# A change to a kernel

A Trainium2 kernel in Tile. Each change is traced through the code before it is run; then its result is given, and at the end why.

## The inputs

From the reference program:

~~~python
D_MODEL = 1024
BATCH = 1
SEQ = 2048
DEPTH = 2
D_MIX = D_MODEL
DN_HEADS = 4
DN_DK = 128
DN_DV = 128
DN_CONV = 4
DN_CHUNK = 64
DN_WIDTH = DN_HEADS * DN_DV
DN_KEY_WIDTH = DN_HEADS * DN_DK
GLA_HEADS = 4
GLA_DK = 64
GLA_DV = 128
GLA_GATE_RANK = 16
GLA_TAU = 16.0
GLA_CHUNK = 16
GLA_WIDTH = GLA_HEADS * GLA_DV
GLA_KEY_WIDTH = GLA_HEADS * GLA_DK
IN_SIZES = (DN_KEY_WIDTH, DN_KEY_WIDTH, DN_WIDTH,
            DN_WIDTH,
            DN_HEADS, DN_HEADS,
            GLA_KEY_WIDTH, GLA_KEY_WIDTH, GLA_WIDTH,
            GLA_WIDTH,
            GLA_GATE_RANK)
D_IN_PROJ = 3 * 512 + 512 + 4 + 4 + 256 + 256 + 512 + 512 + 16
DEEPNORM_ALPHA = (2.0 * DEPTH) ** 0.25
DEEPNORM_BETA = (8.0 * DEPTH) ** -0.25
NORM_EPS = 1e-6
kernel_name = "hymba_style_gdn_gla_deepnorm"
_drawn_inputs = setup_inputs
def setup_inputs(seed: int = 0) -> dict:
    key = jax.random.key(seed)
    ks = jax.random.split(key, 12)
    f32 = jnp.float32
    x = jax.random.normal(ks[0], (BATCH, SEQ, D_MODEL), f32)
    col_scale = jnp.concatenate([
        jnp.ones((2 * DN_KEY_WIDTH,), f32),
        jnp.full((DN_WIDTH,), DEEPNORM_BETA, f32),
        jnp.ones((DN_WIDTH + 2 * DN_HEADS + 2 * GLA_KEY_WIDTH,), f32),
        jnp.full((GLA_WIDTH,), DEEPNORM_BETA, f32),
        jnp.ones((GLA_WIDTH + GLA_GATE_RANK,), f32)])
    w_in = jax.random.normal(ks[1], (DEPTH, D_MODEL, D_IN_PROJ), f32) * (D_MODEL ** -0.5) * col_scale
    conv_w = jax.random.normal(ks[2], (DEPTH, DN_CONV, DN_KEY_WIDTH * 2 + DN_WIDTH), f32) * (DN_CONV ** -0.5)
    dn_a_log = jnp.log(jax.random.uniform(ks[3], (DEPTH, DN_HEADS), f32, 1.0, 16.0))
    dt = jnp.exp(jax.random.uniform(ks[4], (DEPTH, DN_HEADS), f32, math.log(1e-3), math.log(1e-1)))
    dn_dt_bias = dt + jnp.log(-jnp.expm1(-dt))
    gla_gate_w2 = jax.random.normal(ks[5], (DEPTH, GLA_GATE_RANK, GLA_KEY_WIDTH), f32) * (GLA_GATE_RANK ** -0.5)
    gla_gate_b = 0.1 * jax.random.normal(ks[6], (DEPTH, GLA_KEY_WIDTH), f32)
    dn_norm_g = 1.0 + 0.02 * jax.random.normal(ks[7], (DEPTH, DN_DV), f32)
    gla_norm_g = 1.0 + 0.02 * jax.random.normal(ks[8], (DEPTH, GLA_DV), f32)
    w_out = jax.random.normal(ks[9], (DEPTH, D_MIX, D_MODEL), f32) * (D_MIX ** -0.5) * DEEPNORM_BETA
    ln_g = 1.0 + 0.02 * jax.random.normal(ks[10], (DEPTH, D_MODEL), f32)
    ln_b = 0.02 * jax.random.normal(ks[11], (DEPTH, D_MODEL), f32)
    return {"x": x, "w_in": w_in, "conv_w": conv_w, "dn_a_log": dn_a_log,
            "dn_dt_bias": dn_dt_bias, "gla_gate_w2": gla_gate_w2, "gla_gate_b": gla_gate_b,
            "dn_norm_g": dn_norm_g, "gla_norm_g": gla_norm_g, "w_out": w_out,
            "ln_g": ln_g, "ln_b": ln_b}
def setup_inputs(seed=0):
    import zlib
    import numpy as np
    out = dict(_drawn_inputs(seed))
    spreads = {}
    factors = {'gla_gate_b': 5.837, 'dn_norm_g': 8.0, 'gla_norm_g': 8.0}
    for name, (base, spread) in spreads.items():
        noise = np.random.default_rng([zlib.crc32(name.encode()), seed]).standard_normal(out[name].shape)
        drawn = base * np.exp(spread * noise) if base else spread * noise
        out[name] = __import__('jax').numpy.asarray(drawn.astype(out[name].dtype))
    for name, factor in factors.items():
        out[name] = (out[name] * factor).astype(out[name].dtype)
    return out
~~~

## The kernel

This version passes the check below.

~~~python
import math
from contextlib import ExitStack
from functools import partial
import concourse.bass as bass
import concourse.tile as tile
from concourse import mybir
from concourse._compat import with_exitstack
F32 = mybir.dt.float32
F32R = mybir.dt.float32r
U8 = mybir.dt.uint8
AF = mybir.ActivationFunctionType
ALU = mybir.AluOpType
AX = mybir.AxisListType
PSUM = bass.MemoryType.PSUM
DRAM = bass.MemoryType.DRAM
P = 128
D = 1024
KT = D // P
BLK = 512
NC = BLK // P
HALF = 1024
NB = HALF // BLK
NCH = HALF // P
EPS = 1e-6
TAU = 16.0
Q0, K0, V0, Z0, B0, GQ0, GK0, GV0, GZ0, GR0 = 0, 512, 1024, 1536, 2048, 2056, 2312, 2568, 3080, 3592
SLOTS = {"xt": 4, "wh": 3, "wl": 3, "wr": 2, "oT": 10, "kT": 3, "kd": 3, "dec": 2, "U": 2, "Nn": 2, "lf": 2, "g4": 4,
         "qT": 2, "vb": 2, "raw": 2, "y": 3, "o": 2, "cc": 4, "ncc": 2, "sk": 2, "rk": 4, "sqq": 2, "ssd": 2, "rsd": 2,
         "ssq": 2, "rs": 2, "edec": 2, "bst": 2, "bmv": 2, "rst": 2, "nb": 2, "U32": 2}
BANKS = {"pj": 2, "tr": 3, "ch": 2, "mg": 1}
LEVELS_BLOCK = (64, 32, 16)
LEVELS_MASK = (8, 4, 2, 1)
@with_exitstack
def hymba_trunk(ctx: ExitStack, tc, x, w_in, conv_w, dn_a_log, dn_dt_bias, gla_gate_w2, gla_gate_b,
                dn_norm_g, gla_norm_g, w_out, ln_g, ln_b, out):
    nc = tc.nc
    depth = w_in.shape[0]
    seq = x.shape[1]
    n_half = seq // HALF
    alpha = (2.0 * 2) ** 0.25
    cp = ctx.enter_context(tc.tile_pool(name="cp", bufs=1))
    sb = ctx.enter_context(tc.tile_pool(name="sb", bufs=2))
    ps = ctx.enter_context(tc.tile_pool(name="ps", bufs=2, space=PSUM))
    dr = ctx.enter_context(tc.tile_pool(name="dr", bufs=2, space=DRAM))
    uid = [0]
    def T(shape, tag, dt=F32):
        uid[0] += 1
        return sb.tile(shape, dt, tag=tag, name=f"{tag}_{uid[0]}", bufs=SLOTS.get(tag, 1))
    def PS(shape, tag):
        uid[0] += 1
        return ps.tile(shape, F32, tag=tag, name=f"{tag}_{uid[0]}", bufs=BANKS[tag])
    def C(shape, name, dt=F32):
        return cp.tile(shape, dt, tag=name, name=name)
    def small(w, tag):
        return T([P, w], tag)
    ident = C([P, P], "ident")
    tri = C([P, P], "tri")
    strict = C([P, P], "strict")
    ones = C([P, P], "ones")
    nc.gpsimd.memset(ones, 1.0)
    nc.gpsimd.affine_select(out=ident, in_=ones, pattern=[[1, P]], base=0, channel_multiplier=-1,
                            compare_op=ALU.is_equal, fill=0.0)
    nc.gpsimd.affine_select(out=tri, in_=ones, pattern=[[1, P]], base=0, channel_multiplier=-1,
                            compare_op=ALU.is_ge, fill=0.0)
    nc.gpsimd.affine_select(out=strict, in_=ones, pattern=[[-1, P]], base=0, channel_multiplier=1,
                            compare_op=ALU.is_gt, fill=0.0)
    mhalf = C([P, 8], "mhalf")
    nc.gpsimd.memset(mhalf, -0.5)
    phalf = C([P, 8], "phalf")
    nc.gpsimd.memset(phalf, 0.5)
    m0 = C([P, 32], "m0")
    for r in range(0, P, 32):
        nc.gpsimd.tensor_copy(m0[r:r + 32], ident[r:r + 32, r:r + 32])
        nc.gpsimd.memset(m0[r:r + 16, 16:32], 1.0)
    lmask = {}
    for s in LEVELS_MASK:
        n = 64 // s
        t1 = T([P, 64], "tmp")
        nc.gpsimd.affine_select(out=t1.rearrange("p (n s) -> p n s", s=s),
                                in_=ones[:, 0:64].rearrange("p (n s) -> p n s", s=s),
                                pattern=[[-2 * s, n], [0, s]], base=0, channel_multiplier=1,
                                compare_op=ALU.is_ge, fill=0.0)
        nc.gpsimd.affine_select(out=t1.rearrange("p (n s) -> p n s", s=s),
                                in_=t1.rearrange("p (n s) -> p n s", s=s),
                                pattern=[[2 * s, n], [0, s]], base=s - 1, channel_multiplier=-1,
                                compare_op=ALU.is_ge, fill=0.0)
        m = C([P, 16], f"lm{s}", U8)
        for r in range(0, P, 32):
            nc.gpsimd.tensor_copy(m[r:r + 32], t1[r:r + 32, r // 2:r // 2 + 16])
        lmask[s] = m
    oh8 = C([P, 8], "oh8")
    nc.gpsimd.affine_select(out=oh8, in_=ones[:, 0:8], pattern=[[-16, 8]], base=0, channel_multiplier=1,
                            compare_op=ALU.is_ge, fill=0.0)
    nc.gpsimd.affine_select(out=oh8, in_=oh8, pattern=[[16, 8]], base=15, channel_multiplier=-1,
                            compare_op=ALU.is_ge, fill=0.0)
    bd4 = C([P, 4], "bd4")
    nc.gpsimd.affine_select(out=bd4, in_=ones[:, 0:4], pattern=[[-32, 4]], base=0, channel_multiplier=1,
                            compare_op=ALU.is_ge, fill=0.0)
    nc.gpsimd.affine_select(out=bd4, in_=bd4, pattern=[[32, 4]], base=31, channel_multiplier=-1,
                            compare_op=ALU.is_ge, fill=0.0)
    tinit = C([P, 4, 32], "tinit")
    nc.gpsimd.memset(tinit, 0.0)
    for r in range(4):
        nc.vector.tensor_copy(tinit[:, r, :].rearrange("p (g r) -> p g r", r=4)[:, :, r], oh8)
    halo = C([P, 12, 3], "halo")
    qpad = [C([P, NC, 2, 64], f"qpad{i}") for i in range(2)]
    for t in qpad:
        nc.gpsimd.memset(t, 0.0)
    cw = C([P, 48], "cw")
    cwh = C([P, 48], "cwh")
    gd = C([P, 1], "gd")
    gg = C([P, 1], "gg")
    w2b = C([50, 256], "w2b", F32R)
    part = C([50, 2], "part")
    nc.gpsimd.affine_select(out=part[:, 0:1], in_=ones[0:50, 0:1], pattern=[[0, 1]], base=32, channel_multiplier=-1,
                            compare_op=ALU.is_ge, fill=0.0)
    nc.gpsimd.affine_select(out=part[:, 1:2], in_=ones[0:50, 0:1], pattern=[[0, 1]], base=-33, channel_multiplier=1,
                            compare_op=ALU.is_ge, fill=0.0)
    dtb = C([P, 4], "dtb")
    nega = C([P, 4], "nega")
    def bc(ap, n):
        return ap.unsqueeze(2).to_broadcast([ap.shape[0], ap.shape[1], n])
    def load_w(src, n_k, width_parts, k0=0):
        raw = T([P, n_k, sum(w for _, w in width_parts)], "wr")
        o = 0
        for c0, w in width_parts:
            nc.sync.dma_start(raw[:, :, o:o + w],
                              src[k0 * P:(k0 + n_k) * P, c0:c0 + w].rearrange("(k p) c -> p k c", p=P))
            o += w
        hi = T([P, n_k, o], "wh", F32R)
        nc.scalar.copy(hi, raw)
        lo = T([P, n_k, o], "wl", F32R)
        nc.vector.tensor_tensor(out=lo, in0=raw, in1=hi.bitcast(F32), op=ALU.subtract)
        return hi, lo
    def load_group(l, c0):
        return load_w(w_in[l], KT, [(c0, P)])
    later, anchor, tables = [], [], []
    def issue_after(ins, prev):
        tc.add_manual_dep(ins.ins, prev.ins.name,
                          mybir.DependencyInfo(mybir.DependencyClass.NoSync, mybir.DependencyReason.DATA),
                          reason="order")
    def run_later():
        while later:
            later.pop(0)()
    def proj_group(w, xtb):
        hi, lo = w
        xh, xl = xtb
        acc = PS([P, BLK], "pj")
        for k in range(KT):
            nc.tensor.matmul(acc, hi[:, k, :], xh[:, k, :], start=(k == 0), stop=False)
            nc.tensor.matmul(acc, hi[:, k, :], xl[:, k, :], start=False, stop=False)
        for k in range(KT):
            nc.tensor.matmul(acc, lo[:, k, :], xh[:, k, :], start=False, stop=(k == KT - 1))
        return acc
    def load_row(src, t):
        row = T([P, D], "g4")
        nc.sync.dma_start(row, src[t:t + P, :])
        return row
    def prep_xt(rows):
        hi = T([P, KT, BLK], "xt", F32R)
        lo = T([P, KT, BLK], "xt", F32R)
        for c in range(NC):
            row = rows[c]
            for kk in range(0, KT, 4):
                pt = PS([P, 4, P], "tr")
                for j in range(4):
                    nc.tensor.transpose(pt[:, j, :], row[:, (kk + j) * P:(kk + j + 1) * P], ident)
                h = hi[:, kk:kk + 4, c * P:(c + 1) * P]
                nc.scalar.copy(h, pt)
                nc.vector.tensor_tensor(out=lo[:, kk:kk + 4, c * P:(c + 1) * P], in0=pt,
                                        in1=h.bitcast(F32), op=ALU.subtract)
        return hi, lo
    def layer_params(l):
        nc.gpsimd.memset(halo, 0.0)
        cwr = T([48, P], "Tb")
        nc.sync.dma_start(cwr, conv_w[l].rearrange("k (g p) -> (k g) p", p=P))
        pt = PS([P, 48], "tr")
        nc.tensor.transpose(pt, cwr, ident[:48, :48])
        nc.vector.tensor_copy(cw, pt)
        nc.vector.tensor_scalar(out=cwh, in0=cw, scalar1=0.5, scalar2=None, op0=ALU.mult)
        nc.sync.dma_start(gd, dn_norm_g[l].rearrange("(p o) -> p o", o=1))
        nc.sync.dma_start(gg, gla_norm_g[l].rearrange("(p o) -> p o", o=1))
        raw = T([50, 256], "Y")
        w2, bias = gla_gate_w2[l], gla_gate_b[l].rearrange("(o e) -> o e", o=1)
        for r, w in ((0, w2), (16, bias), (17, w2), (33, bias), (34, w2)):
            nc.sync.dma_start(raw[r:r + w.shape[0], :], w)
        nc.scalar.copy(w2b, raw)
        nc.vector.tensor_tensor(out=raw, in0=raw, in1=w2b.bitcast(F32), op=ALU.subtract)
        nc.vector.tensor_scalar(out=raw, in0=raw, scalar1=part[:, 1:2], scalar2=None, op0=ALU.mult)
        nc.vector.scalar_tensor_tensor(out=w2b, in0=w2b.bitcast(F32), scalar=part[:, 0:1], in1=raw, op0=ALU.mult,
                                       op1=ALU.add)
        nc.sync.dma_start(dtb, dn_dt_bias[l].partition_broadcast(P))
        nc.sync.dma_start(nega, dn_a_log[l].partition_broadcast(P))
        nc.scalar.activation(nega, nega, AF.Exp)
        nc.vector.tensor_scalar(out=nega, in0=nega, scalar1=-1.0, scalar2=None, op0=ALU.mult)
    def load_v(l, p, with_small, between=lambda: None):
        parts = [(GV0 + 256 * p, 256)]
        if with_small:
            parts += [(GR0, 16), (B0, 8)]
        ws = []
        for k0, n in (((0, 3), (3, 3), (6, 2)) if with_small else ((0, 4), (4, 4))):
            h, lo = load_w(w_in[l], n, parts, k0)
            between()
            ws += [(h[:, i, :], lo[:, i, :]) for i in range(n)]
        return ws
    def proj_v(ws, xtb, b, sm):
        wd = ws[0][0].shape[-1]
        v = T([P, NC, 256], "g4")
        xh, xl = xtb
        for c in range(NC):
            acc = PS([P, BLK], "pj")[:, 0:wd]
            cs = slice(c * P, (c + 1) * P)
            for k in range(KT):
                nc.tensor.matmul(acc, xh[:, k, cs], ws[k][0], start=(k == 0), stop=False)
                nc.tensor.matmul(acc, xh[:, k, cs], ws[k][1], start=False, stop=False)
            for k in range(KT):
                nc.tensor.matmul(acc, xl[:, k, cs], ws[k][0], start=False, stop=(k == KT - 1))
            nc.scalar.copy(v[:, c, :], acc[:, 0:256])
            if wd > 256:
                nc.scalar.copy(sm[:, b * NC + c, 34:58], acc[:, 256:280])
        return v
    def dn_gates(sm):
        W = NCH * 4
        v3 = lambda t: t.rearrange("p (c h) -> p c h", h=4)
        beta = small(W, "beta")
        tables.append(tc.keep_in_program_order(nc.scalar.preload_act_table_set("natural_log_exp_and_others")))
        issue_after(nc.scalar.activation(v3(beta), sm[:, :, 50:54], AF.Exp, scale=-1.0), tables[-1])
        nc.vector.tensor_scalar(out=beta, in0=beta, scalar1=1.0, scalar2=None, op0=ALU.add)
        nc.vector.reciprocal(beta, beta)
        g = small(W, "g")
        nc.vector.tensor_tensor(out=v3(g), in0=sm[:, :, 54:58],
                                in1=dtb.unsqueeze(1).to_broadcast([P, NCH, 4]), op=ALU.add)
        e = small(W, "ge")
        nc.scalar.activation(e, g, AF.Abs)
        nc.scalar.activation(e, e, AF.Exp, scale=-1.0)
        nc.scalar.activation(e, e, AF.Ln, bias=1.0)
        nc.vector.scalar_tensor_tensor(out=g, in0=g, scalar=0.0, in1=e, op0=ALU.max, op1=ALU.add)
        nc.vector.tensor_tensor(out=v3(g), in0=v3(g), in1=nega.unsqueeze(1).to_broadcast([P, NCH, 4]),
                                op=ALU.mult)
        pg = PS([P, 3, W], "ch")
        nc.tensor.matmul(pg[:, 0, :], tri, g, start=True, stop=True)
        nc.tensor.matmul(pg[:, 1, :], strict, g, start=True, stop=True)
        nc.tensor.matmul(pg[:, 2, :], ones, g, start=True, stop=True)
        eg = T([P, 4, W], "eg")
        nc.scalar.activation(eg[:, 0:3, :], pg, AF.Exp)
        nc.vector.tensor_scalar(out=eg[:, 3, :], in0=eg[:, 0, :], scalar1=-1.0, scalar2=None, op0=ALU.mult)
        ngc = small(W, "gc")
        nc.vector.tensor_scalar(out=ngc, in0=pg[:, 0, :], scalar1=-1.0, scalar2=None, op0=ALU.mult)
        pr = PS([W, P], "ch")
        nc.tensor.matmul(pr, g, tri, start=True, stop=True)
        row = T([W, P], "Tb")
        nc.vector.tensor_copy(row, pr)
        grow = dr.tile([NCH, 4, P], F32, tag="gr", name=f"gr_{uid[0]}", bufs=2)
        nc.sync.dma_start(grow.rearrange("c h t -> (c h) t"), row)
        return (beta, eg), (ngc, grow)
    def dn_decay(cums, n, decd):
        ngc, grow = cums
        h, b = divmod(n, NB)
        d = T([P, NC, P], "dec")
        nc.sync.dma_start(d, grow[b * NC:(b + 1) * NC, h, :].unsqueeze(0).to_broadcast([P, NC, P]))
        nc.gpsimd.affine_select(out=d, in_=d, pattern=[[0, NC], [1, P]], base=0, channel_multiplier=-1,
                                compare_op=ALU.is_ge, fill=-1e30)
        for c in range(NC):
            i = (b * NC + c) * 4 + h
            r = nc.scalar.activation(d[:, c, :], d[:, c, :], AF.Exp, bias=ngc[:, i:i + 1])
            if n == 0 and c == 0:
                issue_after(r, anchor[-1])
        nc.sync.dma_start(decd[n].rearrange("p (c t) -> p c t", c=NC), d)
    def gla_split(sm):
        hi, lo, gr = sm[:, :, 0:16], sm[:, :, 17:33], sm[:, :, 34:50]
        nc.scalar.copy(hi.bitcast(F32R), gr)
        nc.vector.tensor_tensor(out=lo, in0=gr, in1=hi, op=ALU.subtract)
        nc.vector.tensor_copy(gr, hi)
    def gla_gates(sm, p, b):
        pt = PS([50, NC, P], "tr")
        for c in range(NC):
            nc.tensor.transpose(pt[:, c, :], sm[:, b * NC + c, 0:50], ident)
        grT = T([50, BLK], "y", F32R)
        nc.vector.tensor_copy(grT, pt.rearrange("p c t -> p (c t)"))
        pz = PS([P, BLK], "tr")
        nc.tensor.matmul(pz, w2b[:, p * P:(p + 1) * P], grT, start=True, stop=True)
        a = T([P, 515], "raw")[:, 0:BLK]
        nc.scalar.activation(a, pz, AF.Abs)
        issue_after(nc.scalar.activation(a, a, AF.Exp, scale=-1.0), tables[-1])
        nc.scalar.activation(a, a, AF.Ln, bias=1.0)
        nc.vector.scalar_tensor_tensor(out=a, in0=pz, scalar=0.0, in1=a, op0=ALU.min, op1=ALU.subtract)
        B = T([P, BLK], "lf")
        for c in range(NC):
            cs = slice(c * P, (c + 1) * P)
            nc.vector.tensor_tensor_scan(out=B[:, cs], data0=ones, data1=a[:, cs], initial=0.0,
                                         op0=ALU.mult, op1=ALU.add)
        return B
    def finish_head(o, gain):
        pt = PS([P, NC, P], "ch")
        for c in range(NC):
            tc.keep_in_program_order(nc.tensor.transpose(pt[:, c, :], o[:, c, :], ident))
        oT = T([P, BLK], "oT")
        nc.scalar.activation(oT, pt.rearrange("p c t -> p (c t)"), AF.Copy, scale=gain)
        return oT
    def gla_qk(pq, pk):
        qT = T([P, BLK], "qT")
        kT = T([P, BLK], "kT")
        nc.scalar.activation(qT, pq, AF.Copy, scale=0.125)
        nc.scalar.copy(kT, pk)
        return qT, kT
    def gla_block(p, qk, B, v, S):
        it = 1.0 / TAU
        qT, kT = qk
        B3 = B.rearrange("p (c t) -> p c t", c=NC)
        QE = T([P, BLK], "vb")
        EB = T([P, BLK], "y")
        anchor.append(nc.scalar.activation(EB, B, AF.Exp, scale=it))
        nc.vector.tensor_tensor(out=QE, in0=qT, in1=EB, op=ALU.mult)
        edec = small(NC, "edec")
        nc.vector.tensor_copy(edec, EB.rearrange("p (c t) -> p c t", c=NC)[:, :, P - 1])
        A = T([P, NC, 2, P], "g4")
        nc.gpsimd.memset(A, 0.0)
        banks = [PS([P, BLK], "tr") for _ in range(2)]
        d32 = [t[:, 0:256].rearrange("p (k c i) -> p k c i", k=2, c=NC) for t in banks]
        d64 = [t[0:64, 256:512].rearrange("p (c i) -> p c i", c=NC) for t in banks]
        for c in range(NC):
            for h in range(2):
                for j in range(0, P, 32):
                    r, cs = slice(64 * h, 64 * h + 64), slice(c * P + j, c * P + j + 32)
                    nc.tensor.matmul(d32[h][j:j + 32, 0, c, :], kT[r, cs], qT[r, cs], start=True, stop=True)
        def level(s):
            n = BLK // (2 * s)
            w = T([P, 515], "raw")[:, 0:BLK]
            w3 = w.rearrange("p (n t) -> p n t", n=n)
            Bn = B.rearrange("p (n t) -> p n t", n=n)
            nc.vector.tensor_tensor(out=w3, in0=Bn, in1=Bn[:, :, s - 1:s].to_broadcast([P, n, 2 * s]),
                                    op=ALU.subtract)
            nc.scalar.activation(w3[:, :, 0:s], w3[:, :, 0:s], AF.Exp, scale=-it)
            nc.scalar.activation(w3[:, :, s:], w3[:, :, s:], AF.Exp, scale=it)
            lv = T([P, BLK], "y")
            l3 = lv.rearrange("p (n t) -> p n t", n=n)
            nc.vector.tensor_tensor(out=l3[:, :, 0:s], in0=w3[:, :, 0:s],
                                    in1=kT.rearrange("p (n t) -> p n t", n=n)[:, :, 0:s], op=ALU.mult)
            nc.vector.tensor_tensor(out=l3[:, :, s:], in0=w3[:, :, s:],
                                    in1=qT.rearrange("p (n t) -> p n t", n=n)[:, :, s:], op=ALU.mult)
            return lv
        for s in LEVELS_BLOCK:
            lv = level(s)
            for c in range(NC):
                for h in range(2):
                    r = slice(64 * h, 64 * h + 64)
                    for j in range(0, P, 2 * s):
                        dst = (d64[h][:, c, :] if s == 64 else d32[h][j:j + s, 1, c, :] if s == 32
                               else d32[h][j:j + s, 0, c, s:])
                        nc.tensor.matmul(dst, lv[r, c * P + j:c * P + j + s], lv[r, c * P + j + s:c * P + j + 2 * s],
                                         start=True, stop=True)
        run_later()
        Ad = T([P, NC, 2, 32], "Y")
        for h in range(2):
            nc.scalar.copy(A[0:64, :, h, 64:128], d64[h])
            for j in (0, 64):
                nc.scalar.copy(A[j:j + 32, :, h, j + 32:j + 64], d32[h][j:j + 32, 1])
            nc.vector.tensor_tensor(out=Ad[:, :, h, :], in0=d32[h][:, 0], in1=m0.unsqueeze(1).to_broadcast([P, NC, 32]),
                                    op=ALU.mult)
        for s in LEVELS_MASK:
            n = BLK // (2 * s)
            q3 = qT.rearrange("p (n t) -> p n t", n=n)[:, :, s:]
            Bn = B.rearrange("p (n t) -> p n t", n=n)
            w = T([P, 515], "raw")[:, 0:BLK]
            if s > 1:
                w3 = w.rearrange("p (n t) -> p n t", n=n)
                nc.vector.tensor_tensor(out=w3, in0=Bn, in1=Bn[:, :, s - 1:s].to_broadcast([P, n, 2 * s]),
                                        op=ALU.subtract)
                nc.scalar.activation(w3[:, :, 0:s], w3[:, :, 0:s], AF.Exp, scale=-it)
                nc.scalar.activation(w3[:, :, s:], w3[:, :, s:], AF.Exp, scale=it)
                e3 = w3[:, :, s:]
                nc.vector.tensor_tensor(out=w3[:, :, 0:s], in0=w3[:, :, 0:s],
                                        in1=kT.rearrange("p (n t) -> p n t", n=n)[:, :, 0:s], op=ALU.mult)
                left = w
            else:
                e3 = w[:, 0:n].unsqueeze(2)
                nc.vector.tensor_tensor(out=e3, in0=Bn[:, :, 1:2], in1=Bn[:, :, 0:1], op=ALU.subtract)
                nc.scalar.activation(e3, e3, AF.Exp, scale=it)
                left = kT
            qp = qpad[s in (8, 2)]
            for h in range(2):
                r = slice(64 * h, 64 * h + 64)
                dst = qp[r, :, h, :].rearrange("p c (n s) -> p c n s", s=s)
                c4 = lambda t: t[r].rearrange("p (c n) s -> p c n s", c=NC)
                nc.vector.tensor_tensor(out=dst, in0=c4(e3), in1=c4(q3), op=ALU.mult)
            pl = PS([P, NC, 2, 16], "tr")
            for c in range(NC):
                for j in range(0, P, 32):
                    nc.tensor.matmul(pl[j:j + 32, c, :, :], left[:, c * P + j:c * P + j + 32],
                                     qp[:, c, :, j // 2:j // 2 + 16], start=True, stop=True)
            dst = Ad.rearrange("p c h (n t) -> p (c h) n t", t=2 * s)[:, :, :, s:]
            msk = lmask[s].rearrange("p (n s) -> p n s", s=s).unsqueeze(1).to_broadcast([P, 2 * NC, 16 // s, s])
            nc.vector.copy_predicated(dst, msk, pl.rearrange("p c h (n s) -> p (c h) n s", s=s))
        for j in range(0, P, 32):
            copy = nc.vector.tensor_copy if j % 64 else nc.scalar.copy
            copy(A[j:j + 32, :, :, j:j + 32], Ad[j:j + 32])
        KE = T([P, 515], "raw")[:, 0:BLK]
        nc.vector.tensor_tensor(out=KE.rearrange("p (c t) -> p c t", c=NC),
                                in0=B3[:, :, P - 1:P].to_broadcast([P, NC, P]), in1=B3, op=ALU.subtract)
        nc.scalar.activation(KE, KE, AF.Exp, scale=it)
        nc.vector.tensor_tensor(out=KE, in0=KE, in1=kT, op=ALU.mult)
        pt = PS([P, NC, P], "tr")
        for c in range(NC):
            nc.tensor.transpose(pt[:, c, :], KE[:, c * P:(c + 1) * P], ident)
        kend = T([P, NC, P], "kd")
        nc.scalar.copy(kend, pt)
        os_ = [T([P, NC, P], "o") for _ in range(2)]
        ssq = small(2 * NC, "ssq")
        for c in range(NC):
            cs = slice(c * P, (c + 1) * P)
            pn = PS([P, P], "mg")
            for h in range(2):
                r = slice(64 * h, 64 * h + 64)
                po = PS([P, P], "ch")
                nc.tensor.matmul(po, A[:, c, h, :], v[:, c, h * P:(h + 1) * P], start=True, stop=False)
                nc.tensor.matmul(po, QE[r, cs], S[r, :], start=False, stop=True)
                nc.scalar.activation(T([P, P], "sq", mybir.dt.bfloat16), po, AF.Square, scale=P ** -0.5, accum_out=ssq[:, 2 * c + h:2 * c + h + 1])
                nc.vector.tensor_copy(os_[h][:, c, :], po)
                nc.tensor.matmul(pn[r, :], kend[:, c, r], v[:, c, h * P:(h + 1) * P], start=True, stop=True)
            nc.vector.scalar_tensor_tensor(out=S, in0=S, scalar=edec[:, c:c + 1], in1=pn, op0=ALU.mult, op1=ALU.add)
            s2 = ssq[:, 2 * c:2 * c + 2]
            nc.vector.tensor_scalar(out=s2, in0=s2, scalar1=EPS, scalar2=None, op0=ALU.add)
            nc.gpsimd.tensor_tensor(out=s2, in0=s2, in1=mhalf[:, 0:2], op=ALU.pow)
            for h in range(2):
                nc.scalar.activation(os_[h][:, c, :], os_[h][:, c, :], AF.Copy, scale=ssq[:, 2 * c + h:2 * c + h + 1])
        return [(os_[h], gg) for h in range(2)]
    def conv_silu(acc, grp, dst_tag, by_tanh=False):
        raw = T([P, 515], "raw")
        nc.gpsimd.tensor_copy(raw[:, 0:3], halo[:, grp, :])
        nc.scalar.copy(raw[:, 3:515], acc)
        nc.gpsimd.tensor_copy(halo[:, grp, :], raw[:, 512:515])
        w = cwh if by_tanh else cw
        y = T([P, BLK], "y")
        nc.scalar.activation(y, acc, AF.Copy, scale=w[:, 36 + grp:37 + grp])
        for k in (2, 1, 0):
            nc.vector.scalar_tensor_tensor(out=y, in0=raw[:, k:k + BLK], scalar=w[:, 12 * k + grp:12 * k + grp + 1],
                                           in1=y, op0=ALU.mult, op1=ALU.add)
        dst = T([P, BLK], dst_tag)
        if by_tanh:
            nc.scalar.activation(dst, y, AF.Tanh)
            nc.vector.scalar_tensor_tensor(out=dst, in0=dst, scalar=1.0, in1=y, op0=ALU.add, op1=ALU.mult)
        else:
            nc.scalar.activation(dst, y, AF.Silu)
        return dst
    def transpose4(src):
        pt = PS([P, NC, P], "tr")
        for c in range(NC):
            nc.tensor.transpose(pt[:, c, :], src[:, c * P:(c + 1) * P], ident)
        return pt
    def sumsq4(pt, dst):
        for c in range(NC):
            nc.scalar.activation(T([P, P], "sq", mybir.dt.bfloat16), pt[:, c, :], AF.Square, accum_out=dst[:, c:c + 1])
    def diag4(Nb):
        return bass.AP(Nb.tensor, Nb.offset, [Nb.ap[0], (4 * 32 + 4, 8), (32, 4), (1, 4)])
    def dn_cols(gates, h, b):
        beta, eg = gates
        hs = lambda t: t.rearrange("p (c h) -> p c h", h=4)[:, b * NC:(b + 1) * NC, h]
        return hs(beta), eg.rearrange("p f (c h) -> p f c h", h=4)[:, :, b * NC:(b + 1) * NC, h]
    def dn_keys(l, h, b, wk, xtb, gates, decd):
        beta, eg = dn_cols(gates, h, b)
        dec = T([P, NC, P], "dec")
        nc.sync.dma_start(dec, decd[h * NB + b].rearrange("p (c t) -> p c t", c=NC))
        kT = conv_silu(proj_group(wk, xtb), 4 + h, "kT", h == 0 and b == 0)
        pt = transpose4(kT)
        sk = small(NC, "sk")
        sumsq4(pt, sk)
        nc.vector.tensor_scalar(out=sk, in0=sk, scalar1=EPS, scalar2=None, op0=ALU.add)
        kd = T([P, NC, P], "kd")
        nc.vector.tensor_tensor(out=kd, in0=pt, in1=bc(eg[:, 1], P), op=ALU.mult)
        cc = small(NC, "cc")
        nc.vector.reciprocal(cc, sk)
        nc.vector.tensor_tensor(out=cc, in0=cc, in1=beta, op=ALU.mult)
        ncc = small(NC, "ncc")
        nc.vector.tensor_scalar(out=ncc, in0=cc, scalar1=-1.0, scalar2=None, op0=ALU.mult)
        rk = small(NC, "rk")
        nc.gpsimd.tensor_tensor(out=rk, in0=sk, in1=phalf[:, 0:NC], op=ALU.pow)
        pk = PS([P, NC, P], "tr")
        for c in range(NC):
            ks = kT[:, c * P:(c + 1) * P]
            nc.tensor.matmul(pk[:, c, :], ks, ks, start=True, stop=True)
        Nn = T([P, NC, P], "Nn")
        for c in range(NC):
            nc.vector.scalar_tensor_tensor(out=Nn[:, c, :], in0=pk[:, c, :], scalar=ncc[:, c:c + 1], in1=dec[:, c, :],
                                           op0=ALU.mult, op1=ALU.mult)
        Nd = T([P, NC, 32], "Nd")
        for r in range(4):
            rs_ = slice(32 * r, 32 * r + 32)
            if r % 2:
                nc.vector.tensor_copy(Nd[rs_], Nn[rs_, :, rs_])
            else:
                nc.scalar.copy(Nd[rs_], Nn[rs_, :, rs_])
        nd = dr.tile([NC, P, 32], F32, tag="nd", name=f"nd_{l}_{h}_{b}_{uid[0]}", bufs=3)
        nc.sync.dma_start(nd.rearrange("c p i -> p c i"), Nd)
        Nb = T([P, 32, 32], "g4")
        nc.sync.dma_start(Nb, nd.rearrange("c (r j) i -> (c r) (j i)", r=4).unsqueeze(0).to_broadcast([8, 16, 1024]))
        V = T([P, 8, 4, 4], "V")
        nc.vector.tensor_copy(V, diag4(Nb))
        nc.gpsimd.memset(V.rearrange("p n j i -> p n (j i)")[:, :, 0:16:5], 1.0)
        t8 = T([P, 8, 2], "t8")
        def axpy(dst, a, m, w):
            nc.vector.tensor_tensor(out=t8[:, :, 0:w], in0=a, in1=m, op=ALU.mult)
            nc.vector.tensor_tensor(out=dst, in0=dst, in1=t8[:, :, 0:w], op=ALU.add)
        axpy(V[:, :, 0, 2:3], V[:, :, 0, 1:2], V[:, :, 1, 2:3], 1)
        axpy(V[:, :, 0, 3:4], V[:, :, 0, 1:2], V[:, :, 1, 3:4], 1)
        axpy(V[:, :, 0:2, 3], V[:, :, 0:2, 2], V[:, :, 2, 3:4].to_broadcast([P, 8, 2]), 2)
        Tb = T([P, 4, 32], "Tb")
        NbT = Nb.rearrange("p j i -> p i j")
        for n in range(8):
            w, t4 = 4 * n, tinit[:, :, 4 * n:4 * n + 4]
            if n:
                tmp = T([P, 16 * 32], "tmp")[:, 0:16 * w].rearrange("p (c i j) -> p c i j", c=4, i=4)
                nc.vector.tensor_tensor(out=tmp, in0=Tb[:, :, 0:w].unsqueeze(2).to_broadcast([P, 4, 4, w]),
                                        in1=NbT[:, w:w + 4, 0:w].unsqueeze(1).to_broadcast([P, 4, 4, w]), op=ALU.mult)
                R = T([P, 4, 4], "R")
                nc.vector.tensor_reduce(R, tmp, axis=AX.X, op=ALU.add)
                nc.vector.tensor_tensor(out=R, in0=R, in1=t4, op=ALU.add)
            else:
                R = t4
            t2 = T([P, 16 * 32], "tmp")[:, 0:64].rearrange("p (c i j) -> p c i j", c=4, i=4)
            nc.vector.tensor_tensor(out=t2, in0=R.unsqueeze(2).to_broadcast([P, 4, 4, 4]),
                                    in1=V[:, n].rearrange("p j i -> p i j").unsqueeze(1).to_broadcast([P, 4, 4, 4]),
                                    op=ALU.mult)
            nc.vector.tensor_reduce(Tb[:, :, w:w + 4], t2, axis=AX.X, op=ALU.add)
        ud = dr.tile([NC, 4, 8, 4, 32], F32, tag="ud", name=f"ud_{l}_{h}_{b}_{uid[0]}", bufs=3)
        nc.sync.dma_start(ud.rearrange("c r g s i -> g (c r) (s i)"), Tb)
        U32 = T([P, NC, 32], "U32")
        nc.sync.dma_start(U32, ud.rearrange("c r g s i -> (r g s) c i"))
        return kT, kd, dec, cc, rk, Nn, U32
    def dn_merge(keys):
        kT, kd, dec, cc, rk, Nn, U32 = keys
        U = T([P, NC, P], "U")
        nc.vector.tensor_tensor(out=U.rearrange("p c (r i) -> p c r i", r=4),
                                in0=U32.unsqueeze(2).to_broadcast([P, NC, 4, 32]),
                                in1=bd4.unsqueeze(1).unsqueeze(3).to_broadcast([P, NC, 4, 32]), op=ALU.mult)
        T32 = T([P, NC, 32], "Nd")
        T64 = T([64, NC, 64], "T64")
        nc.gpsimd.memset(T64[0:32, :, 32:64], 0.0)
        nc.vector.transpose(T32.rearrange("p c i -> p (c i)"), U32.rearrange("p c i -> p (c i)"))
        nc.vector.tensor_copy(T64[0:32, :, 0:32], T32[0:32])
        nc.scalar.copy(T64[32:64, :, 32:64], T32[32:64])
        py = PS([P, NC, 32], "mg")
        for c in range(NC):
            for a in (0, 64):
                nc.tensor.matmul(py[a + 32:a + 64, c, :], Nn[a:a + 32, c, a + 32:a + 64], T32[a:a + 32, c, :],
                                 start=True, stop=True)
        Y = T([P, NC, 64], "Y")[:, :, 0:32]
        nc.scalar.copy(Y[32:64], py[32:64])
        nc.vector.tensor_copy(Y[96:128], py[96:128])
        pz = PS([P, NC, 32], "mg")
        for c in range(NC):
            for a in (0, 64):
                nc.tensor.matmul(pz[a:a + 32, c, :], Y[a + 32:a + 64, c, :], U32[a + 32:a + 64, c, :],
                                 start=True, stop=True)
            nc.tensor.matmul(pz[32:64, c, :], U32[32:64, c, :], Y[32:64, c, :], start=True, stop=True)
        nc.vector.tensor_copy(U[0:32, :, 32:64], pz[0:32])
        nc.scalar.copy(T64[32:64, :, 0:32], pz[32:64])
        nc.vector.tensor_copy(U[64:96, :, 96:128], pz[64:96])
        py = PS([P, NC, 64], "mg")
        for c in range(NC):
            nc.tensor.matmul(py[64:128, c, :], Nn[0:64, c, 64:128], T64[:, c, :], start=True, stop=True)
        Y2 = T([P, NC, 64], "Y")
        nc.scalar.copy(Y2[64:128], py[64:128])
        pz = PS([64, NC, 64], "mg")
        for c in range(NC):
            nc.tensor.matmul(pz[:, c, :], Y2[64:128, c, :], U[64:128, c, 64:128], start=True, stop=True)
        nc.scalar.copy(U[0:64, :, 64:128], pz)
        return U
    def dn_rest(h, b, wv, wq, xtb, gates, keys, S):
        kT, kd, dec, cc, rk = keys[0:5]
        _, eg = dn_cols(gates, h, b)
        pt = transpose4(conv_silu(proj_group(wv, xtb), 8 + h, "y"))
        vb = T([P, NC, P], "vb")
        nc.vector.tensor_tensor(out=vb, in0=pt, in1=bc(rk, P), op=ALU.mult)
        qT = conv_silu(proj_group(wq, xtb), h, "qT")
        pa = PS([P, NC, P], "tr")
        for c in range(NC):
            cs = slice(c * P, (c + 1) * P)
            nc.tensor.matmul(pa[:, c, :], kT[:, cs], qT[:, cs], start=True, stop=True)
        at = T([P, NC, P], "at")
        nc.vector.tensor_tensor(out=at, in0=pa, in1=dec, op=ALU.mult)
        sq_ = small(NC, "sqq")
        sumsq4(transpose4(qT), sq_)
        nc.vector.tensor_scalar(out=sq_, in0=sq_, scalar1=128.0 * EPS, scalar2=128.0 * EPS * EPS,
                                op0=ALU.mult, op1=ALU.add)
        U = dn_merge(keys)
        o = T([P, NC, P], "o")
        ssq = small(NC, "ssd")
        def scale_o(c):
            tc.keep_in_program_order(
                nc.scalar.activation(o[:, c, :], o[:, c, :], AF.Copy, scale=ssq[:, c:c + 1]))
        for c in range(NC):
            cs = slice(c * P, (c + 1) * P)
            p1 = PS([P, 2, P], "ch")
            nc.tensor.matmul(p1[:, 0, :], kT[:, cs], S, start=True, stop=True)
            nc.tensor.matmul(p1[:, 1, :], qT[:, cs], S, start=True, stop=True)
            rr = T([P, P], "rr")
            nc.vector.scalar_tensor_tensor(out=rr, in0=p1[:, 0, :], scalar=eg[:, 3, c:c + 1], in1=vb[:, c, :],
                                           op0=ALU.mult, op1=ALU.add)
            qs = T([P, P], "qs")
            nc.scalar.activation(qs, p1[:, 1, :], AF.Copy, scale=eg[:, 0, c:c + 1])
            p2 = PS([P, P], "ch")
            nc.tensor.matmul(p2, U[:, c, :], rr, start=True, stop=True)
            vn = T([P, P], "vn")
            nc.vector.tensor_scalar(out=vn, in0=p2, scalar1=cc[:, c:c + 1], scalar2=None, op0=ALU.mult)
            if c:
                scale_o(c - 1)
            p3 = PS([P, 2, P], "ch")
            nc.tensor.matmul(p3[:, 0, :], kd[:, c, :], vn, start=True, stop=True)
            nc.tensor.matmul(p3[:, 1, :], at[:, c, :], vn, start=True, stop=True)
            if c == 0:
                run_later()
            nc.vector.scalar_tensor_tensor(out=S, in0=S, scalar=eg[:, 2, c:c + 1], in1=p3[:, 0, :],
                                           op0=ALU.mult, op1=ALU.add)
            nc.vector.tensor_tensor(out=o[:, c, :], in0=qs, in1=p3[:, 1, :], op=ALU.add)
            nc.scalar.activation(T([P, P], "sq", mybir.dt.bfloat16), o[:, c, :], AF.Square, scale=P ** -0.5,
                                 accum_out=ssq[:, c:c + 1])
            s1 = ssq[:, c:c + 1]
            nc.vector.tensor_tensor(out=s1, in0=s1, in1=sq_[:, c:c + 1], op=ALU.add)
            nc.gpsimd.tensor_tensor(out=s1, in0=s1, in1=mhalf[:, 0:1], op=ALU.pow)
        scale_o(NC - 1)
        return o, gd
    def gate(w, xtb, get, by_tanh=False):
        acc = proj_group(w, xtb)
        oT = get()
        y = T([P, BLK], "y")
        if by_tanh:
            nc.scalar.activation(y, acc, AF.Tanh, scale=0.5)
            nc.vector.scalar_tensor_tensor(out=y, in0=y, scalar=1.0, in1=acc, op0=ALU.add, op1=ALU.mult)
            nc.vector.scalar_tensor_tensor(out=oT, in0=oT, scalar=0.5, in1=y, op0=ALU.mult, op1=ALU.mult)
        else:
            nc.scalar.activation(y, acc, AF.Silu)
            nc.vector.tensor_tensor(out=oT, in0=oT, in1=y, op=ALU.mult)
    def load_wo(l, n):
        hi = T([P, KT, BLK], "xt", F32R)
        lo = T([P, KT, BLK], "xt", F32R)
        for k in range(0, KT, 2):
            ks = slice(k, k + 2)
            raw = T([P, 2, BLK], "g4")
            nc.sync.dma_start(raw, w_out[l][k * P:(k + 2) * P, n * BLK:(n + 1) * BLK]
                              .rearrange("(k p) c -> p k c", p=P))
            nc.scalar.copy(hi[:, ks, :], raw)
            nc.vector.tensor_tensor(out=lo[:, ks, :], in0=raw, in1=hi[:, ks, :].bitcast(F32), op=ALU.subtract)
        return hi, lo
    def split_o(c, oTs, og):
        b, cs = c // NC, slice((c % NC) * P, (c % NC + 1) * P)
        oh = T([P, KT, P], "wh", F32R)
        ol = T([P, KT, P], "wl", F32R)
        gl = T([P, 4, P], "o")
        nc.sync.dma_start(gl, og[b][:, :, cs].rearrange("h p t -> p h t"))
        parts = [(slice(e, e + 1), oTs[e][b][:, cs].unsqueeze(1)) for e in range(4)] + [(slice(4, 8), gl)]
        for ks, src in parts:
            nc.scalar.copy(oh[:, ks, :], src)
            nc.vector.tensor_tensor(out=ol[:, ks, :], in0=src, in1=oh[:, ks, :].bitcast(F32), op=ALU.subtract)
        return oh, ol
    def out_half(o2, wo, n, y, st):
        (oh, ol), (wh, wl) = o2, wo
        acc = PS([P, BLK], "pj")
        for k in range(KT):
            nc.tensor.matmul(acc, oh[:, k, :], wh[:, k, :], start=(k == 0), stop=False)
            nc.tensor.matmul(acc, oh[:, k, :], wl[:, k, :], start=False, stop=False)
        for k in range(KT):
            nc.tensor.matmul(acc, ol[:, k, :], wh[:, k, :], start=False, stop=(k == KT - 1))
        nc.vector.scalar_tensor_tensor(out=y, in0=y, scalar=alpha, in1=acc, op0=ALU.mult, op1=ALU.add)
        nc.vector.bn_stats(st[:, n, :], y)
    def norm_rows(ys, st, lng, lnb, dst):
        mv = T([P, 2], "bmv")
        nc.vector.bn_aggr(mv, st)
        rst = small(1, "rst")
        nc.vector.tensor_scalar(out=rst, in0=mv[:, 1:2], scalar1=EPS, scalar2=None, op0=ALU.add)
        nc.gpsimd.tensor_tensor(out=rst, in0=rst, in1=mhalf[:, 0:1], op=ALU.pow)
        for n, y in enumerate(ys):
            nc.vector.scalar_tensor_tensor(out=y, in0=y, scalar=mv[:, 0:1], in1=lng[n], op0=ALU.subtract, op1=ALU.mult)
        for n, y in enumerate(ys):
            cs = slice(n * BLK, (n + 1) * BLK)
            nc.vector.scalar_tensor_tensor(out=y, in0=y, scalar=rst, in1=lnb[n], op0=ALU.mult, op1=ALU.add)
            nc.sync.dma_start(dst[:, cs], y)
    def out_proj(l, so, do, src, dst, oTs, og, wo, last):
        lng, lnb = [], []
        for dst_, src_, tag in ((lng, ln_g[l], "dec"), (lnb, ln_b[l], "Nn")):
            for n in range(2):
                t = T([P, BLK], tag)
                nc.sync.dma_start(t, src_[n * BLK:(n + 1) * BLK].partition_broadcast(P))
                dst_.append(t)
        for c0 in range(0, NCH, 2):
            cks = (c0, c0 + 1)
            o2, ys, sts = {}, {}, {}
            order = [(c, n) for c in cks for n in range(2)] if c0 < NCH - 2 or last else [(c, n) for n in range(2) for c in cks]
            for c, n in order:
                if n == 0:
                    ys[c] = [T([P, BLK], t) for t in ("kT", "kd")]
                    for i in range(2):
                        nc.sync.dma_start(ys[c][i], src[so + c * P:so + (c + 1) * P, i * BLK:(i + 1) * BLK])
                    o2[c] = split_o(c, oTs, og)
                    sts[c] = T([P, 2, 6], "bst")
                out_half(o2[c], wo[n], n, ys[c][n], sts[c])
                if n == 1:
                    norm_rows(ys[c], sts[c], lng, lnb, dst[do + c * P:do + (c + 1) * P, :])
    cur = x[0]
    for l in range(depth):
        if l == depth - 1:
            nxt = out[0]
        else:
            nxt = [dr.tile([HALF, D], F32, tag=f"xs{i}", name=f"xs_{l}_{i}", bufs=1) for i in range(n_half)]
        Sg, Sd = [], []
        for p in range(2):
            s = T([P, P], f"Sg{p}")
            nc.gpsimd.memset(s, 0.0)
            Sg.append(s)
        for h in range(4):
            s = T([P, P], f"Sd{h}")
            nc.gpsimd.memset(s, 0.0)
            Sd.append(s)
        for hf in range(n_half):
            t0 = hf * HALF
            src, so = (cur, t0) if not isinstance(cur, list) else (cur[hf], 0)
            dst, do = (nxt, t0) if not isinstance(nxt, list) else (nxt[hf], 0)
            sm = T([P, NCH, 58], "sm")
            nc.gpsimd.memset(sm, 1.0)
            og = [dr.tile([4, P, BLK], F32, tag=f"og{b}", name=f"og_{l}_{hf}_{b}", bufs=2) for b in range(NB)]
            oTs = [[None] * NB for _ in range(4)]
            keys, wk = {}, {}
            def keys_of(n):
                h, b = divmod(n, NB)
                if h < 4:
                    if b == 0:
                        wk[h] = load_group(l, K0 + P * h)
                    keys[n] = dn_keys(l, h, b, wk[h], xt[b], gates, decd)
            xt, vt, lfs, qk, wqk, og_t = [], {}, {}, {}, {}, {}
            def gla_load(p, b):
                lfs[p, b] = gla_gates(sm, p, b)
                if b == 0:
                    wqk[p] = load_group(l, GQ0 + P * p), load_group(l, GK0 + P * p)
                qk[p, b] = gla_qk(*(proj_group(w, xt[b]) for w in wqk[p]))
            def gla(p, b):
                outs = gla_block(p, qk[p, b], lfs[p, b], vt[p, b], Sg[p])
                og_t[p, b] = [None, None]
                def finish(h):
                    og_t[p, b][h] = finish_head(*outs[h])
                later.extend([lambda: finish(0), lambda: finish(1)])
            rows = [load_row(src, so)]
            wv0 = load_v(l, 0, True)
            rows += [load_row(src, so + c * P) for c in range(1, NC)]
            for b in range(NB):
                if b:
                    rows = [load_row(src, so + b * BLK + c * P) for c in range(NC)]
                xt.append(prep_xt(rows))
                if b == 0 and hf == 0:
                    layer_params(l)
                vt[0, b] = proj_v(wv0, xt[b], b, sm)
            decd = dr.tile([4 * NB, P, BLK], F32, tag="decd", name=f"decd_{l}_{hf}", bufs=2)
            gla_split(sm)
            gates, cums = dn_gates(sm)
            gla_load(0, 0)
            gla(0, 0)
            gla_load(0, 1)
            wv1 = load_v(l, 1, False)
            vt[1, 0] = proj_v(wv1, xt[0], 0, sm)
            for n in range(4):
                dn_decay(cums, n, decd)
            gla(0, 1)
            vt[1, 1] = proj_v(wv1, xt[1], 1, sm)
            gla_load(1, 0)
            gla(1, 0)
            gla_load(1, 1)
            for n in range(4, 4 * NB):
                dn_decay(cums, n, decd)
            keys_of(0)
            def gla_gate(e):
                w = load_group(l, GZ0 + P * e)
                for b in range(NB):
                    get = lambda: og_t[e // 2, b][e % 2]
                    gate(w, xt[b], get, e == 0)
                    nc.sync.dma_start(og[b][e], get())
            def dn_gate(hs, bs=range(NB)):
                for b in bs:
                    for h in hs:
                        if (h, "z") not in wk:
                            wk[h, "z"] = load_group(l, Z0 + P * h)
                        gate(wk[h, "z"], xt[b], lambda: oTs[h][b])
            gla_gate(0)
            gla(1, 1)
            gates_at = {0: (gla_gate, 1), 1: (gla_gate, 2), 2: (gla_gate, 3), 3: (dn_gate, [0]), 5: (dn_gate, [1])}
            def dn_finish(h, b, t):
                oTs[h][b] = finish_head(*t)
            for h in range(4):
                for b in range(NB):
                    n = h * NB + b
                    keys_of(n + 1)
                    if b == 0:
                        wv = load_group(l, V0 + P * h)
                        wq = load_group(l, Q0 + P * h)
                    later.append(partial(dn_finish, h, b, dn_rest(h, b, wv, wq, xt[b], gates, keys.pop(n), Sd[h])))
                    if n in gates_at:
                        f, a = gates_at[n]
                        f(a)
            dn_gate([2, 3], [0])
            dn_gate([2], [1])
            run_later()
            dn_gate([3], [1])
            wo = [load_wo(l, n) for n in range(2)]
            out_proj(l, so, do, src, dst, oTs, og, wo, l == depth - 1 and hf == n_half - 1)
        cur = nxt
_INS = ["x", "w_in", "conv_w", "dn_a_log", "dn_dt_bias", "gla_gate_w2", "gla_gate_b", "dn_norm_g", "gla_norm_g",
        "w_out", "ln_g", "ln_b"]
def kernel(**inputs):
    import numpy as _np
    import concourse.bacc as _bacc
    import concourse.tile as _tile
    from concourse import mybir as _mybir
    from concourse.bass_utils import run_bass_kernel_spmd as _run
    nc = _bacc.Bacc("TRN2", target_bir_lowering=False, num_devices=1)
    arrays, args = {}, []
    for name in _INS:
        a = _np.ascontiguousarray(inputs[name])
        arrays[f"in_{name}_dram"] = a
        args.append(nc.dram_tensor(f"in_{name}_dram", a.shape, _mybir.dt.from_np(a.dtype), kind="ExternalInput").ap())
    args.append(nc.dram_tensor("out_0_dram", inputs["x"].shape, F32, kind="ExternalOutput").ap())
    with _tile.TileContext(nc) as tc:
        hymba_trunk(tc, *args)
    r = _run(nc, [arrays], core_ids=[0])
    return r.results[0]["out_0_dram"]
~~~

## The check

Each version is built for the chip and then run in the instruction-level simulator with its race detector on. The run must end, and the outputs must be finite and agree with the reference within bounds. A version can fail by a data race, a semaphore race, a deadlock, NaN or inf, wrong values, a read of memory that it has not written, or a refusal by the build. The simulator fills memory that was never written with NaN and refuses most reads of bytes that still belong to an earlier tile. Tile gives a tile its slot at its first write; tiles of one tag take their slots in the order in which the code first writes them, while other ready work may be reordered; a deadlock over slots is found when the kernel is built.

## Change 1, to the kernel above

~~~diff
--- before.py
+++ after.py
@@ -404,26 +404,29 @@
             nc.tensor.transpose(pt[:, c, :], KE[:, c * P:(c + 1) * P], ident)
         kend = T([P, NC, P], "kd")
         nc.scalar.copy(kend, pt)
-        os_ = [T([P, NC, P], "o") for _ in range(2)]
+        os_ = T([P, NC, 2, P], "g4")
         ssq = small(2 * NC, "ssq")
         for c in range(NC):
             cs = slice(c * P, (c + 1) * P)
             pn = PS([P, P], "mg")
+            po = PS([P, 2, P], "ch")
             for h in range(2):
                 r = slice(64 * h, 64 * h + 64)
-                po = PS([P, P], "ch")
-                nc.tensor.matmul(po, A[:, c, h, :], v[:, c, h * P:(h + 1) * P], start=True, stop=False)
-                nc.tensor.matmul(po, QE[r, cs], S[r, :], start=False, stop=True)
-                nc.scalar.activation(T([P, P], "sq", mybir.dt.bfloat16), po, AF.Square, scale=P ** -0.5, accum_out=ssq[:, 2 * c + h:2 * c + h + 1])
-                nc.vector.tensor_copy(os_[h][:, c, :], po)
+                nc.tensor.matmul(po[:, h, :], A[:, c, h, :], v[:, c, h * P:(h + 1) * P], start=True, stop=False)
+                nc.tensor.matmul(po[:, h, :], QE[r, cs], S[r, :], start=False, stop=True)
+            for h in range(2):
+                r = slice(64 * h, 64 * h + 64)
                 nc.tensor.matmul(pn[r, :], kend[:, c, r], v[:, c, h * P:(h + 1) * P], start=True, stop=True)
+            nc.vector.tensor_copy(os_[:, c], po)
+            for h in range(2):
+                nc.scalar.activation(T([P, P], "sq", mybir.dt.bfloat16), po[:, h, :], AF.Square, scale=P ** -0.5, accum_out=ssq[:, 2 * c + h:2 * c + h + 1])
             nc.vector.scalar_tensor_tensor(out=S, in0=S, scalar=edec[:, c:c + 1], in1=pn, op0=ALU.mult, op1=ALU.add)
             s2 = ssq[:, 2 * c:2 * c + 2]
             nc.vector.tensor_scalar(out=s2, in0=s2, scalar1=EPS, scalar2=None, op0=ALU.add)
             nc.gpsimd.tensor_tensor(out=s2, in0=s2, in1=mhalf[:, 0:2], op=ALU.pow)
             for h in range(2):
-                nc.scalar.activation(os_[h][:, c, :], os_[h][:, c, :], AF.Copy, scale=ssq[:, 2 * c + h:2 * c + h + 1])
-        return [(os_[h], gg) for h in range(2)]
+                nc.scalar.activation(os_[:, c, h], os_[:, c, h], AF.Copy, scale=ssq[:, 2 * c + h:2 * c + h + 1])
+        return [(os_[:, :, h], gg) for h in range(2)]
     def conv_silu(acc, grp, dst_tag, by_tanh=False):
         raw = T([P, 515], "raw")
         nc.gpsimd.tensor_copy(raw[:, 0:3], halo[:, grp, :])
~~~

### Trace

**Step 1, the hunk.**
- `os_` changes from two `[P, NC, P]` tiles of tag "o" (2 slots) to one `[P, NC, 2, P]` tile of tag "g4" (4 slots).
- `po` changes from two `[P, P]` "ch" tiles per chunk to one `[P, 2, P]` tile per chunk.
- The four `po` matmuls now come first, then the two `pn` matmuls.
- One DVE copy moves both heads, and the two Square reductions follow it.
- The scaling and the return use `os_[:, c, h]` and `os_[:, :, h]`.

**Step 2, shapes and bytes.** The new `os_` is 4·2·128·4 = 4096 bytes per partition. The g4 tiles already there are `row` 1024·4, `v` 4·256·4, `A` 4·2·128·4, `Nb` 32·32·4 and the `raw` of `load_wo` 2·512·4, all 4096, so the slot size and the SBUF total stay put. `po` is 2·128·4 = 1024 bytes, inside one 2 KiB bank. `nc.vector.tensor_copy(os_[:, c], po)` has `[128, 2, 128]` on both sides, fp32, PSUM to SBUF on the Vector engine, with one PSUM input. That is legal.

**Step 3, indices at the reader.** `finish_head` takes `o[:, c, :]` with `o = os_[:, :, h]`, of shape `[P, 4, P]` and row step 256 elements. Each transpose input is `[P, P]` with unit inner step. For c=0, h=1 it starts at element 128; for c=3, h=1 at 3·256+128 = 896, ending at 1024. Chunk c writes elements 256c to 256c+255, so all 1024 are written before the transposes. The column order of `ssq`, `2*c + h`, is unchanged. In `gla`, `outs[h]` is still a pair `(tile view, gg)`.

**Step 4, can g4 deadlock?** `os_` now lives until `run_later` of a later block. The live set is followed in first-write order.
- Rows of b=0: 4 slots, each released by the transposes of its own c. `vt00` follows. The rows of b=1 rotate through the other three. Then `vt01`.
- `gla(0,0)`: `vt00, vt01, A00`, then `os00`, which makes four. The block finishes with no further g4 slot, and `vt00` and `A00` go.
- `vt10 = proj_v(...)`: `vt01, os00, vt10`.
- `gla(0,1)`: `A01` is the fourth. `run_later()` stands before `os_ = T(...)`; its eight transposes read `os00` and release it. Then `os01`: `vt01, vt10, A01, os01`.

The tight point is `os01`. It needs `os00` gone, and those transposes need "ch" banks and "oT" slots, neither of which waits for `os01`. The cycle does not form.

**Step 5, remaining g4 trips.**
- `vt11`: `vt10, os01, vt11`. `gla(1,0)`: `A10` makes four, `run_later` frees `os01`, `os10` takes it.
- `keys_of(0)`: `vt11, os10, Nb0`. `gla(1,1)`: `A11` makes four at most; `os10` is finished, then `os11`.
- `keys_of(1)`: `Nb1` comes after `os11` in order, with `vt11, A11, os11, Nb1` possible once `Nb0` is read out. `Nb0`'s readers, the V copy and the n loop, need no later g4 tile.
- `dn_rest` at `c == 0` runs `run_later()` and drops `os11`. `load_wo` and the next half's rows start with none of these held.

Could `vt10`, now held until `gla(0,0)` ends, block that block through "pj"? `gla_block` takes tr, ch, mg banks and no "pj". No cycle appears there either.

**Step 6, do two accumulation groups share a bank?** For each h:

`nc.tensor.matmul(po[:, h, :], A[...], ..., start=True, stop=False)`
`nc.tensor.matmul(po[:, h, :], QE[r, cs], S[r, :], start=False, stop=True)`

The Trainium skill's PSUM page states that a starting matmul clears the written-bits of the whole bank on its quadrants. In code order h=0 starts, accumulates and is complete. h=1 then starts, clears the bits but not h=0's data, and accumulates on its own columns. Nothing adds to `po[:, 0]` afterwards, so both sums are right in this order.

**Step 7, can that order be broken?** At c=1 the h=0 `QE·S` product waits for the DVE update of `S` from chunk 0, while h=1's `A·v` needs only `A` and `v`, ready earlier. If a scheduler raised h=1's start above h=0's second matmul, the cleared bit would, on a chip, make `QE·S` overwrite `A·v`, giving finite wrong values. The column ranges are disjoint, so an element-wise tracker would give no edge. However, Tile's tracker works by bank within a tensor, and for two TensorE instructions it keeps queue order. Both halves are one tile in one bank, so the second matmul of h=0 stays ahead of the start of h=1. TensorE completes matmuls in program order, and the output spans the same partitions. How that order is enforced inside the scheduler is not printed, so this remains the weakest closure.

**Step 8, the readers of `po`.** The DVE copy and the ACT Squares both read one bank. Read against read on the same bank and quadrant collides by the same PSUM page. The bank tracker serializes pairs from two engines, so the Squares come after the copy. The next `po` takes the other "ch" bank; chunk 2's `po` waits for the release of chunk 0's, after its copy and both Squares.

**Step 9, `pn` and `S`.** `pn[r, :]` for h=0 writes partitions 0–63 and h=1 64–127. These are different quadrants, so each start leaves the other alone. Both `QE·S` reads of chunk c precede the DVE update of `S` in code, giving a WAR edge; chunk c+1 reads the new `S`. The single "mg" bank is released by that update.

**Step 10, the scaling.** ACT scales `os_[:, c, h]` in place after the DVE copy and after GpSimd's pow on `s2`. `po` is read by the Squares, not `os_`, so the scaling cannot spoil the sum of squares.

**Step 11, weighing.** Shapes, slots and bank reuse close. The riskiest new access is h=1's starting matmul into the bank that holds h=0's sum; it is closed by the line order of the two matmuls inside `for h in range(2)` together with the bank-level queue order. If that order were not held, the sums would be wrong on a chip. The forecast is a pass.

Verdict before the run: it passes the check (chance of passing: 76 in 100).

### Result

The version failed with a data race.

~~~text
PsumBankConflict: PSUM bank conflict (core 0): PE WRITE(ch_112_922) and the earlier PE WRITE(ch_112_922) both use PSUM bank 5, partitions 0-31, and nothing orders them: the earlier instruction is PE instruction #509 and engine PE is only synchronized with PE instructions through #496. PSUM collision: two Tensor Engine matmuls from different row tiles (stationary operands at SBUF partitions 0 and 64, tiling mode 64x128) write the same PSUM bank quadrant (partitions 0-127 and 0-127) without ordering. The PE array runs different row tiles of one tiling mode concurrently; on trn2 this is NRT error 1004 (PSUM_COLLISION) at 4 or more fp32 columns per matmul and silently wrong sums at 1-2 columns.
Prior Instruction I-924 :  PE Matmult out=[dt.float32@ch_112_922_set:[[256, 128], [1, 128]]] in=[dt.float32@Sg0_5_148_set:[[128, 64], [1, 128]], dt.float32@vb_85_678_set:[[512, 64], [1, 128]]] start_tensor_calc=False stop_tensor_calc=True tile_size=(64, 128) tile_position=(0, 0) 
Current Instruction I-926 :  PE Matmult out=[dt.float32@ch_112_922_set+128:[[256, 128], [1, 128]]] in=[dt.float32@Sg0_5_148_set+8192:[[128, 64], [1, 128]], dt.float32@vb_85_678_set+32768:[[512, 64], [1, 128]]] start_tensor_calc=False stop_tensor_calc=True tile_size=(64, 128) tile_position=(64, 0)  update:S[PE_49]+=4
~~~

## Trying a fix

Two unordered Tensor Engine writes meet in PSUM bank 5, tile `ch_112_922`. I-924 is h=0's `QE[r, cs]`·`S[r, :]`: 64 rows from partition 0, row tile (0, 0). I-926 is h=1's: `Sg0` offset 8192 = 64·128 and `vb` offset 32768 = 64·512 both mean partition 64, row tile (64, 0), with output 128 columns further. PE is synchronized through #496, while the earlier write is #509, so queue order covers nothing here; the full-height `A`·`v` matmul between them supplies no wait. The line `po = PS([P, 2, P], "ch")` put both heads in one bank. Here each row tile is given its own bank. Two `[P, P]` tiles fit the two "ch" slots; zero-padding to full height would cost SBUF. `d32`/`d64` already separate heads, and `pn` contracts all 128 rows.

~~~diff
--- before.py
+++ after.py
@@ -410,15 +410,16 @@
             cs = slice(c * P, (c + 1) * P)
             pn = PS([P, P], "mg")
-            po = PS([P, 2, P], "ch")
+            po = [PS([P, P], "ch") for _ in range(2)]
             for h in range(2):
                 r = slice(64 * h, 64 * h + 64)
-                nc.tensor.matmul(po[:, h, :], A[:, c, h, :], v[:, c, h * P:(h + 1) * P], start=True, stop=False)
-                nc.tensor.matmul(po[:, h, :], QE[r, cs], S[r, :], start=False, stop=True)
+                nc.tensor.matmul(po[h], A[:, c, h, :], v[:, c, h * P:(h + 1) * P], start=True, stop=False)
+                nc.tensor.matmul(po[h], QE[r, cs], S[r, :], start=False, stop=True)
             for h in range(2):
                 r = slice(64 * h, 64 * h + 64)
                 nc.tensor.matmul(pn[r, :], kend[:, c, r], v[:, c, h * P:(h + 1) * P], start=True, stop=True)
-            nc.vector.tensor_copy(os_[:, c], po)
             for h in range(2):
-                nc.scalar.activation(T([P, P], "sq", mybir.dt.bfloat16), po[:, h, :], AF.Square, scale=P ** -0.5, accum_out=ssq[:, 2 * c + h:2 * c + h + 1])
+                nc.vector.tensor_copy(os_[:, c, h], po[h])
+            for h in range(2):
+                nc.scalar.activation(T([P, P], "sq", mybir.dt.bfloat16), po[h], AF.Square, scale=P ** -0.5, accum_out=ssq[:, 2 * c + h:2 * c + h + 1])
             nc.vector.scalar_tensor_tensor(out=S, in0=S, scalar=edec[:, c:c + 1], in1=pn, op0=ALU.mult, op1=ALU.add)
             s2 = ssq[:, 2 * c:2 * c + 2]
~~~

The two row tiles now write different live PSUM tiles, hence different banks. Each bank is reused only after its DVE copy and its Square, neither of which needs a later "ch" tile, so two slots suffice. `os_` stays one "g4" tile, the matmul order stays, and SBUF does not grow; only the joint copy becomes two. The remaining risk is a second fault hidden behind the first, chiefly in the new "g4" lifetime, but the build already accepted those slots. A pass is expected. Chance of passing: 93 in 100.

The patched version passed the check.

The run confirms that one bank per head removes the reported race and that the rest of the change, with `os_` in "g4", passes; the patched version was not run on a chip. The patch cures the fault and gives up the shared `po` tile and the joint Vector copy, which becomes one copy per head.

## Why change 1 failed

The deciding rule is on the Trainium skill's PSUM page: different row tiles must not write one bank and quadrant at the same time, and software has to keep them apart. Before the change, `po = PS([P, P], "ch")` inside the head loop did so, with one bank per head.

A chip can be harmed: for such writes that overlap in time, that page gives error 1004 at four or more fp32 columns, and each of these writes 128. Whether these two overlap on a chip, with the full-height `A`·`v` matmul between them, was not run.

The trace in hindsight. Step 7 went wrong. It said that "for two TensorE instructions it keeps queue order" and took that as closing the hazard. Queue order is enough except across row tiles of one tiling mode that write one bank and quadrant, which need their own PSUM tiles or a wait or an explicit drain between them; the step dropped that exception. It also leaned on matmuls completing in program order, which does not stop two row tiles from writing a bank at the same time.

The printed lines showed it: `r = slice(64 * h, 64 * h + 64)` selects the stationary rows of `QE[r, cs]`, so h picks the row tile.

Step 6 asked only about written-bits, and Step 8 about DVE against ACT and the reuse of the "ch" banks; neither compared the row groups of the writers. Step 11 named the right bank but took h=1's starting matmul as the risky writer and feared reordering. That start has 128 stationary rows and is not in the reported pair. Step 9, on `pn`, holds.

To carry over. When outputs that had separate PSUM tiles are packed into one bank, compare the start partitions of the stationary operands of all matmuls that write it. Contractions of fewer than 128 rows that run in one tiling mode, start at different row tiles and write the same 32-partition quadrants need separate banks, or a wait or an explicit drain that orders them, since TensorE queue order does not keep them apart.
